# A change to a kernel

A Trainium2 kernel in raw Bass. Each change is traced through the code before it is run; then its result is given, and at the end why.

## The inputs

From the reference program:

~~~python
D_MODEL = 1024
BATCH = 1
SEQ = 512
DEPTH = 2
CTX_LEN = 256
GRID_W = 64
DEEPNORM_ALPHA = (2.0 * DEPTH) ** 0.25
DEEPNORM_BETA = (8.0 * DEPTH) ** -0.25
LN_EPS = 1e-6
SSD_HEAD_DIM = 64
D_SSD = D_MODEL
SSD_HEADS = D_SSD // SSD_HEAD_DIM
SSD_GROUPS = 4
SSD_HPG = SSD_HEADS // SSD_GROUPS
SSD_STATE = 128
SSD_CHUNK = 128
CONV_W = 5
CONV_CH = D_SSD + 2 * SSD_GROUPS * SSD_STATE
POOL_GROUPS = 4
POOL_CH = D_MODEL // 8
POOL_WINDOWS = (2, 4, 8, 16)
POOL_OUT = D_MODEL // POOL_GROUPS
PEER_HEADS = 8
N_KEYS = 128
N_EXPERTS = N_KEYS * N_KEYS
PEER_TOPK = 16
PEER_QDIM = 256
D_HALF = PEER_QDIM // 2
PEER_BLOCK = 128
COL_B = D_SSD
COL_C = COL_B + SSD_GROUPS * SSD_STATE
COL_DTF = COL_C + SSD_GROUPS * SSD_STATE
COL_DTB = COL_DTF + SSD_HEADS
SCAN_COLS = COL_DTB + SSD_HEADS
COL_Z = SCAN_COLS
COL_POOL = COL_Z + D_SSD
COL_GP = COL_POOL + POOL_GROUPS * POOL_CH
COL_GS = COL_GP + D_MODEL
W_IN_COLS = COL_GS + D_MODEL
~~~

The reference program's inputs, by name, type and shape:

~~~text
x: float32 [1, 512, 1024]
c: float32 [1, 1024]
ctx: float32 [1, 256, 1024]
c_ctx: float32 [1024]
w_mod: float32 [2, 1024, 6144]
b_mod: float32 [2, 6144]
w_in: float32 [2, 1024, 5664]
conv_w: float32 [2, 5, 2048]
conv_b: float32 [2, 2048]
a_log: float32 [2, 2, 16]
dt_bias: float32 [2, 2, 16]
d_skip: float32 [2, 16]
ssd_norm_g: float32 [2, 1024]
w_ssd_out: float32 [2, 1024, 1024]
pool_w: float32 [2, 4, 128, 256]
pool_scale: float32 [2, 1024]
w_o: float32 [2, 1024, 1024]
ln_g: float32 [2, 2, 1024]
ln_b: float32 [2, 2, 1024]
w_q: float32 [2, 1024, 2048]
sub_keys: float32 [2, 8, 2, 128, 128]
u_tab: float32 [2, 16384, 1024]
v_tab: float32 [2, 16384, 1024]
~~~

## The kernel

This version passes the check below. Parts that the changes do not touch are left out, as marked.

~~~python
from contextlib import ExitStack
import numpy as np
import concourse.bass as bass
from concourse import mybir
F32 = mybir.dt.float32
U32 = mybir.dt.uint32
F32R = mybir.dt.float32r
ALU = mybir.AluOpType
ACT = mybir.ActivationFunctionType
AX_X = mybir.AxisListType.X
LATENT, CONTEXT = 0, 1
P = 128
D = 1024
KT = D // P
# ... lines 15 to 18 left out
HEADS, HEAD_DIM, GROUPS = 16, 64, 4
HPG = HEADS // GROUPS
GW = HPG * HEAD_DIM
# ... lines 22 to 25 left out
PEER_HEADS, N_KEYS, TOPK = 8, 128, 16
# ... lines 27 to 30 left out
WIDE = 256
PC_CONV, PC_BIAS, PC_SCALE, PC_NORM, PC_N = 0, 80, 96, 104, 112
HR_ALOG, HR_BIAS, HR_SKIP, HR_N = 0, 32, 64, 80
W_SCAN, W_Z, W_POOL, W_GP, W_GS, W_SSD, W_O, W_Q, W_MOD = 0, 8, 12, 14, 18, 22, 26, 30, 38
N_MOD = 6 * D // WIDE
N_WIDE = W_MOD + N_MOD
WIDE_SLOTS = 3
# ... lines 38 to 42 left out
QUAD = P // NJ
# ... lines 44 to 46 left out
A_HT, A_XTOK, A_BT, A_CT, A_BTOK, A_ZS, A_HIN, A_SCR, A_ROWS = 0, 4096, 8192, 10240, 12288, 14336, 18432, 24576, 32000
# ... lines 48 to 50 left out
PRE_BLOCKS = {2: 22, 4: 6}
class Bag:
    pass
class Signal:
    def __init__(self, k, name):
        self.sem = k.ctx.enter_context(k.nc.semaphore(name))
        self.base = 0
    def at(self, n):
        return self.base + n
    def advance(self, n):
        self.base += n
def setup(nc, ctx, io):
    k = Bag()
    k.nc, k.ctx, k.io, k.wide_plan, k.wide_next = nc, ctx, io, [], 0
# ... lines 65 to 72 left out
    k.res = sb("residual", [P, 6, D])
# ... lines 74 to 77 left out
    k.gates = alias("pooled_gates", [P, 8, SEQ], "wide_high", dt=F32)
    k.rows = alias("norm_rows", [P, 2, D], "wide_high", NJ * D, dt=F32)
# ... lines 80 to 85 left out
    k.csil = sb("cond_silu", [P, KT, 32])
    k.pick = sb("pick_stream", [P, 2])
    k.hfin = sb("final_states", [P, 2, D])
    k.arena = sb("arena", [P, ARENA])
# ... lines 90 to 96 left out
    k.ps = ctx.enter_context(nc.psum_tensor("banks", [P, 8, BANK], F32))
# ... lines 98 to 100 left out
    k.mod_ready = Signal(k, "mod_ready")
    k.mod_used = Signal(k, "mod_used")
    k.mods_stored = Signal(k, "mods_stored")
    k.late_tokens = Signal(k, "late_tokens")
# ... lines 105 to 107 left out
    k.mod_moved = Signal(k, "mod_moved")
# ... lines 109 to 128 left out
    k.dt_vec = Signal(k, "dt_vec")
    k.dt_act = Signal(k, "dt_act")
    k.cum_ready = Signal(k, "cum_ready")
    k.xs_ready = Signal(k, "xs_ready")
    k.state_ready = Signal(k, "state_ready")
# ... lines 134 to 140 stand in the diff
    k.y_read = Signal(k, "y_read")
    k.inter_ready = Signal(k, "inter_ready")
# ... lines 143 to 174 left out
    k.decay_ready = Signal(k, "decay_ready")
# ... lines 176 to 192 left out
    out, at = [], 0
# ... lines 194 to 200 left out
def load_wides(k, sp, upto):
    upto = min(upto, len(k.wide_plan))
    while k.wide_next < upto:
        n = k.wide_next
        layer, block = k.wide_plan[n]
        if n >= WIDE_SLOTS:
            sp.wait_ge(k.wide_used.sem, n - WIDE_SLOTS + 1)
        sp.dma_start(k.wide[:, n % WIDE_SLOTS].rearrange("p t c -> p (t c)"),
                     k.io["wide"][layer, block]).then_inc(k.wide_landed[n % WIDE_SLOTS].sem, 16)
        k.wide_next += 1
def round_wides(k, act, last):
    while k.next_round <= last:
        n = k.next_round
        act.wait_ge(k.wide_landed[n % WIDE_SLOTS].sem, 16 * (n // WIDE_SLOTS + 1))
        if n - k.cut0 >= HI_SLOTS:
            act.wait_ge(k.wide_used.sem, n - HI_SLOTS + 1)
        for rows in HALVES:
# ... lines 218 to 220 left out
def cut_wides(k, engine, last, unit=None):
    unit = unit or k.nc.gpsimd
    for n in range(k.next_cut, last + 1):
        for half, rows in enumerate(HALVES):
# ... lines 225 to 238 left out
def finish_used(k, pe):
    if k.used_up:
        pe.drain().then_inc(k.wide_used.sem, k.used_up)
        k.used_up = 0
def product(k, pe, out, lhs, rhs, ready=None):
    nc = k.nc
    for kt in range(KT):
# ... lines 246 to 253 left out
        last = nc.tensor.matmul(out, ll, rh, start=False, stop=(kt == KT - 1))
    return last
def turn_tokens(k, pe, NT, tb):
    for kt in range(KT):
# ... lines 258 to 264 left out
    for kt in range(KT):
# ... lines 266 to 273 left out
def modulate_rest(k, dve, v, low, T):
    for kt in range(KT):
        dve.wait_ge(k.h_hi.sem, k.h_hi.at(kt + 1))
        k.nc.vector.tensor_tensor(low[:, kt, 0:T], v.hraw[:, kt % 2, 0:T], k.act_a[:, kt, 0:T].bitcast(F32),
                                  ALU.subtract).then_inc(k.h_ready.sem, 1)
def stage_mods(k):
    nc, io = k.nc, k.io
    cvec, brow, parts = carve(k, KT * 2, 2 * D, 2 * WIDE)
# ... lines 282 to 284 left out
    mods = more_mods(k, 0, 0, brow, parts, 0, 1, n_blk)
    with nc.Block() as block:
        @block.sync
        def _(sp):
# ... lines 289 to 296 left out
            for t in range(2):
                sp.dma_start(k.res[:, t], io["tokens"][t]).then_inc(k.loaded.sem, 16)
# ... lines 299 to 303 left out
        def _(act):
            act.wait_ge(k.cols_loaded.sem, 16)
            act.wait_ge(k.consts_set.sem, 1)
            nc.scalar.activation(k.csil[:, :, 0:2], cvec, ACT.Silu).then_inc(k.h_ready.sem, 1)
# ... lines 308 to 315 left out
        def _(pe):
            pe.wait_ge(k.h_ready.sem, 1)
            pe.wait_ge(k.bias_loaded.sem, 16)
            for i in range(mods.count + 1):
                mods.multiply(pe, i)
            finish_used(k, pe)
    k.loaded.advance(6 * 16)
    k.cols_loaded.advance(16)
    k.h_ready.advance(1)
# ... lines 325 to 336 stand in the diff
            sp.wait_ge(k.mod_kept.sem, kept0 + 16 * r)
        sp.dma_start(rows[0:1, 0:span], io["b_mod"][0:1, layer, cut]).then_inc(k.mod_bias.sem, 16)
    def keep(sp, r):
        cut = slice(first * WIDE + r * span, first * WIDE + (r + 1) * span)
        sp.wait_ge(k.mod_used.sem, used0 + (r + 1) * per)
        sp.dma_start(io["mods"][layer, :, cut], rows[0:2, 0:span]).then_inc(k.mod_kept.sem, 16)
    def multiply(pe, i):
# ... lines 344 to 383 stand in the diff
        x.advance(16 * rounds)
    k.cut0, k.next_round, k.next_cut = k.cut0 + count, k.next_round + count, k.next_cut + count
# ... lines 386 to 388 left out
    (_, xtok, BT, CT, Btok, zs, hin, scr, pcols, hrow, wdt, modc, dts) = carve(
        k, 8 * 512, 4 * D, 4 * 512, 4 * 512, 4 * 512, 4 * D, 6 * D, A_ROWS - A_SCR, PC_N, HR_N, KT * 32, 16, 4 * 288)
# ... lines 391 to 395 left out
    v.scr = scr
    v.raw_hin = hin
    v.dt, v.dta, v.e32, v.eac, v.dte, v.tmp32 = (r(dts[:, i * 128:(i + 1) * 128], 4) for i in range(6))
    v.cum = r(dts[:, 768:768 + 256], 4)
    v.ctot = r(dts[:, 1024:1024 + 128], 4)
# ... lines 401 to 404 left out
def stage_project(k, layer, stream, w0, full):
    nc, io = k.nc, k.io
    T = SEQ if stream == 0 else CTX_LEN
    NT, tb = T // P, (2 if stream == 0 else 0)
    v = mixer_views(k)
    upad = v.scr[:, 0:2 * 520].rearrange("p (a b) -> p a b", a=2)
    acc = v.scr[:, 1040:1040 + 1024].rearrange("p (a b) -> p a b", a=2)
    sx = v.scr[:, 2064:2064 + 1024].rearrange("p (a b) -> p a b", a=2)
# ... lines 413 to 419 stand in the diff
    decay = decay_steps(k, v, NT, 4)
    def sx_or_bt(m):
# ... lines 422 to 426 left out
    with nc.Block() as block:
        @block.sync
        def _(sp):
            sp.dma_start(v.modc, mods[0:2 * D].rearrange("(a t p) -> p a t", a=2, p=P),
                         allow_slow_non_contiguous=True).then_inc(k.cols_loaded.sem, 16)
# ... lines 432 to 442 stand in the diff
            turn_tokens(k, pe, NT, tb)
            def turn(m):
# ... lines 445 to 492 left out
        def _(act):
# ... lines 494 to 505 left out
            for m in range(SCAN_TILES + 1):
                if m % 2 == 0 and 2 <= m:
                    round_wides(k, act, w0 + min(m // 2 + 1, last_cut))
                if m < SCAN_TILES:
# ... lines 510 to 512 left out
                    nc.scalar.copy(upad[:, m % 2, 2:2 + T], k.ps[:, (2 + m) % 4, 0:T]).then_inc(k.padded.sem, 1)
# ... lines 514 to 522 left out
            nc.scalar.copy(dt_parts, k.ps[:, 6, 0:T]).then_inc(k.dt_moved.sem, 1)
            for n in range(zg):
# ... lines 525 to 527 left out
                nc.scalar.activation(v.zs[:, n % NT, (n // NT) * WIDE:(n // NT + 1) * WIDE],
                                     k.ps[:, n % 4, 0:WIDE], ACT.Silu).then_inc(k.z_done.sem, 1)
# ... lines 530 to 586 left out
def decay_steps(k, v, NT, bank):
    nc = k.nc
    nt = slice(0, NT)
    dt = v.dt[:, nt]
    vec0, act0, cum0 = k.dt_vec.base, k.dt_act.base, k.cum_ready.base
    def biased(dve):
# ... lines 593 to 595 left out
        nc.vector.scalar_tensor_tensor(v.e32[:, nt], dt, -1.0, dt, ALU.mult, ALU.min).then_inc(k.dt_vec.sem, 1)
    def logs(act):
        act.wait_ge(k.dt_vec.sem, vec0 + 1)
        nc.scalar.activation(v.e32[:, nt], v.e32[:, nt], ACT.Exp)
        nc.scalar.activation(v.hrow[:, HR_ALOG:HR_ALOG + 32], v.hrow[:, HR_ALOG:HR_ALOG + 32], ACT.Exp)
        act.drain()
        nc.scalar.activation(v.tmp32[:, nt], v.e32[:, nt], ACT.Ln, bias=k.ones[:, 0:1]).then_inc(k.dt_act.sem, 1)
    def steps(dve):
        dve.wait_ge(k.dt_act.sem, act0 + 1)
# ... lines 605 to 611 stand in the diff
            for d in range(2):
                nc.tensor.matmul(k.ps[:, bank, t * 64 + d * 16:t * 64 + d * 16 + 16], k.tri[:, d],
                                 v.dta[:, t, d * 16:d * 16 + 16], start=True, stop=True)
            last = nc.tensor.matmul(k.ps[:, bank, t * 64 + 32:t * 64 + 64], k.ones[:], v.dta[:, t],
                                    start=True, stop=True)
        last.then_inc(k.cum_ready.sem, 1)
    def rests(dve):
# ... lines 619 to 631 stand in the diff
    s = Bag()
    s.biased, s.logs, s.steps, s.sums, s.rests, s.decays, s.weights = biased, logs, steps, sums, rests, decays, weights
    k.dt_vec.advance(3)
# ... lines 635 to 641 stand in the diff
    v = mixer_views(k)
    xs = v.scr[:, 0:2 * D].rearrange("p (a b) -> p a b", a=2)
    hsum = v.scr[:, 2 * D:3 * D]
    ctx = stream == 1
    cum_rows = v.scr[0:32, 3 * D + 512:3 * D + 512 + T].rearrange("p (t c) -> p t c", t=NT)
    kept0 = k.cum_kept.base
# ... lines 648 to 654 stand in the diff
            if mods:
                mods.load(sp, 0)
            if rows:
                sp.wait_ge(k.cum_moved.sem, k.cum_moved.at(1))
                sp.dma_start(io["cum"].rearrange("t r c -> r t c")[:, 0:NT], cum_rows).then_inc(k.cum_kept.sem, 16)
# ... lines 660 to 666 stand in the diff
        def _(dve):
            heads = lambda ap: ap.rearrange("p (h e) -> p h e", h=HEADS)
            def scale_x(n):
                d, t, _ = steps[n]
# ... lines 671 to 695 left out
        def _(act):
            if rows:
                act.wait_ge(k.cum_turned.sem, k.cum_turned.at(1))
                nc.scalar.copy(cum_rows, k.ps[0:32, 0, 0:T].rearrange("p (t c) -> p t c", t=NT)).then_inc(k.cum_moved.sem, 1)
# ... lines 700 to 702 left out
        def _(pe):
# ... lines 704 to 709 left out
            for n, (d, t, o) in enumerate(steps):
# ... lines 711 to 713 left out
                for g in range(GROUPS):
                    last = nc.tensor.matmul(k.ps[:, 2 + 2 * (n % 2) + g // 2, (g % 2) * GW:(g % 2 + 1) * GW],
# ... lines 716 to 722 stand in the diff
    for s in (k.xs_ready, k.state_ready, k.state_added):
        s.advance(len(steps))
    if rows:
        k.cum_turned.advance(1)
# ... lines 727 to 733 stand in the diff
    ctx = stream == 1
    v = mixer_views(k)
    s = v.scr
    cbm = s[:, 0:1024].rearrange("p (d c) -> p d c", d=2)
    cum_rows = s[:, 1024:3072].rearrange("p (a h c) -> p a h c", a=4, h=HPG)
    m_buf = s[:, 3072:5120].rearrange("p (a h c) -> p a h c", a=4, h=HPG)
# ... lines 740 to 743 left out
    ss = v.e32[:, :, 0:GROUPS]
    heads = lambda ap: ap.rearrange("p (h e) -> p h e", h=HEADS)
    units = [(t, d, g) for t in range(NT) for d in range(2) for g in range(GROUPS)]
    order = lambda d, t: t if d == 0 else NT - 1 - t
    inters = [(t, d) for t in range(NT) for d in range(2) if not (ctx and order(d, t) == 0)]
# ... lines 749 to 754 stand in the diff
            def scale_x(t):
                if t >= 2:
                    pool.wait_ge(k.y_ready.sem, k.y_ready.at(t - 1))
                for dd in range(2):
                    pool.tensor_tensor(heads(xd[:, t % 2, dd]), heads(v.xtok[:, t]),
                                       bc(v.dt[:, t, dd * 16:dd * 16 + 16], [P, HEADS, HEAD_DIM]), ALU.mult) \
                        .then_inc(k.xd_ready.sem, 1)
            for t in range(NT):
# ... lines 763 to 775 stand in the diff
                t, d, g = units[n]
                pe.wait_ge(k.m_ready.sem, k.m_ready.at(n + 1))
# ... lines 778 to 795 left out
            for n, (t, d, g) in enumerate(units):
                if d == 1 and g == 0 and t + 1 < NT:
                    both(t + 1)
                if g == 3 - d and (t, d) in inters:
# ... lines 800 to 804 left out
                    for gg in range(GROUPS):
                        last = nc.tensor.matmul(k.ps[:, INT + gg // 2, (gg % 2) * GW:(gg % 2 + 1) * GW],
# ... lines 807 to 812 stand in the diff
            def squares(t):
                act.wait_ge(k.gated.sem, k.gated.at(t + 1))
                for g in range(GROUPS):
                    nc.scalar.activation(sq, v.zs[:, t, g * GW:(g + 1) * GW], ACT.Square,
# ... lines 817 to 822 stand in the diff
                    if (dd, gg) == (1, GROUPS - 1):
                        act.wait_ge(k.y_ready.sem, k.y_ready.at(tt + 1))
                    else:
# ... lines 826 to 839 stand in the diff
        def _(dve):
            def add_y(t):
# ... lines 842 to 864 left out
            def gate(t):
                dve.drain()
                nc.vector.tensor_tensor(v.zs[:, t], v.zs[:, t], ysum, ALU.mult).then_inc(k.gated.sem, 1)
            mask(0, 0)
            for n, (t, d, g) in enumerate(units):
# ... lines 870 to 878 stand in the diff
                    mask(t, 1)
# ... lines 880 to 892 left out
            gate(NT - 1)
# ... lines 894 to 900 stand in the diff
    k.group_summed.advance(n - NT)
# ... lines 902 to 907 stand in the diff
    nc.vector.bn_stats(stats[:, 0:6], row[:, 0:512])
# ... lines 909 to 920 left out
def output_order(NT):
    early = [(q, t) for q in range(2) for t in range(NT)]
    late = [(2, 0), (2, 1), (3, 0)] + [x for t in range(2, NT) for x in ((2, t), (3, t - 1))] + [(3, NT - 1)]
    return early + late
def stage_merge(k, layer, stream, w0):
    nc, io = k.nc, k.io
# ... lines 927 to 929 left out
    ROWS, COLS = (SEQ // GRID_W, GRID_W) if grid else (1, CTX_LEN)
# ... lines 931 to 953 left out
    n_wide = 18
    mods = io["mods"][layer, stream]
    with nc.Block() as block:
        @block.sync
        def _(sp):
            sp.dma_start(pool_w, io["pool_w"][layer]).then_inc(k.loaded.sem, 16)
            ic = (io["icnt_grid"] if grid else io["icnt_line"])
            sp.dma_start(icnt, ic.unsqueeze(0).to_broadcast([P, 4, T])).then_inc(k.loaded.sem, 16)
            for dst, src in ((g1row, mods[2 * D:3 * D]), (lng, io["ln_g"][layer, 0]), (lnb, io["ln_b"][layer, 0])):
                sp.dma_start(dst, src.unsqueeze(0).to_broadcast([P, D])).then_inc(k.loaded.sem, 16)
# ... lines 964 to 1033 left out
        def _(act):
# ... lines 1035 to 1042 left out
            for g in range(4):
# ... lines 1044 to 1046 left out
                nc.scalar.copy(mixed[:, g, 0:T], k.ps[:, g % 2, 0:T]).then_inc(k.pin_copied.sem, 1)
                if g < NT:
                    squares(g)
            nc.scalar.activation(rms[:, 0:NT], v.e32[:, 0:NT, 0:GROUPS], ACT.Sqrt, bias=k.eps[:],
                                 scale=1.0 / GW).then_inc(k.rms_ready.sem, 1)
# ... lines 1052 to 1064 left out
            for kt in range(KT):
                act.wait_ge(k.yt_turned.sem, k.yt_turned.at(kt + 1))
                nc.scalar.activation(k.act_a[:, kt, 0:T], k.ps[:, 6 + kt % 2, 0:T], ACT.Copy,
                                     scale=v.pcols[:, PC_NORM + kt:PC_NORM + kt + 1]).then_inc(k.y_hi.sem, 1)
            for m in range(8):
# ... lines 1070 to 1072 left out
                nc.scalar.copy(k.act_c[:, m, 0:T], merged[:, m, 0:T]).then_inc(k.merged_hi.sem, 1)
# ... lines 1074 to 1080 left out
        def _(dve):
# ... lines 1082 to 1088 left out
            for g, win in enumerate(POOL_WINDOWS):
# ... lines 1090 to 1125 left out
                rows = lambda ap: ap.rearrange("p (r c) -> p r c", r=ROWS)
# ... lines 1127 to 1138 left out
            for t in range(NT):
                y = v.zs[:, t].rearrange("p (g c) -> p g c", g=GROUPS)
                nc.vector.tensor_tensor(y, y, bc(rinv[:, t], [P, GROUPS, GW]), ALU.mult).then_inc(k.yn_ready.sem, 1)
            for m in range(8):
                dve.wait_ge(k.yp_proj.sem, k.yp_proj.at(m + 1))
                dve.wait_ge(k.gp_sig.sem, k.gp_sig.at(m + 1))
                nc.vector.scalar_tensor_tensor(merged[:, m, 0:T], k.ps[:, 4 + m % 2, 0:T],
                                               v.pcols[:, PC_SCALE + m:PC_SCALE + m + 1], sig[:, m % 2, 0:T],
                                               ALU.mult, ALU.mult).then_inc(k.merged0.sem, 1)
# ... lines 1148 to 1154 left out
            def merged_rest(m):
                dve.wait_ge(k.merged_hi.sem, k.merged_hi.at(m + 1))
                nc.vector.tensor_tensor(k.act_e[:, m, 0:T], merged[:, m, 0:T], k.act_c[:, m, 0:T].bitcast(F32),
                                        ALU.subtract).then_inc(k.merged_lo.sem, 1)
# ... lines 1159 to 1168 left out
            for n, (q, t) in enumerate(output_order(NT)):
# ... lines 1170 to 1172 left out
                nc.vector.tensor_tensor(tmp[:, 0:WIDE], k.ps[:, n % 4, 0:WIDE], g1row[:, quarter], ALU.mult).then_inc(k.mix_read.sem, 1)
# ... lines 1174 to 1186 left out
    for x in (k.mix_proj, k.mix_read):
        x.advance(4 * NT)
# ... lines 1189 to 1195 stand in the diff
    s = v.scr
    ld = k.loaded.base
    tiles = k.arena[:, A_HT:A_HT + 4096].rearrange("p (m c) -> p m c", m=X_TILES)
# ... lines 1199 to 1205 left out
    pc = k.arena[:, A_HT:A_HT + ROWS * SW].rearrange("p (r c) -> p r c", r=ROWS)
    rc = k.arena[:, A_HT + 640:A_HT + 640 + 1536].rearrange("p (r c) -> p r c", r=24)
    icnt = v.raw_hin[:, 0:2048].rearrange("p (g c) -> p g c", g=4)
    pool_w = v.raw_hin[:, 2048:3072].rearrange("p (g c) -> p g c", g=4)
    part = v.raw_hin[:, 3072:4096].rearrange("p (a c) -> p a c", a=2)
# ... lines 1211 to 1217 stand in the diff
            for m in range(X_TILES):
# ... lines 1219 to 1225 stand in the diff
                sp.dma_start(v.CT[:, m], io["pre_scan"][X_TILES + B_TILES + m]).then_inc(k.reloaded[2].sem, 16)
            for b in range(4):
                for pair in range(2):
                    sp.dma_start(v.zs[:, 2 * pair:2 * pair + 2, b * WIDE:(b + 1) * WIDE],
                                 io["pre_z"][2 * b + pair].rearrange("p (t c) -> p t c", t=2)).then_inc(k.reloaded[2].sem, 16)
# ... lines 1231 to 1247 stand in the diff
        @block.tensor
        def _(pe):
# ... lines 1250 to 1255 left out
            for m in range(X_TILES + B_TILES):
# ... lines 1257 to 1262 left out
                    pe.wait_ge(k.turn_copied.sem, k.turn_copied.at(m - 3))
                for t in range(NT):
# ... lines 1265 to 1274 stand in the diff
                mix(2 * g + 1)
                if g == 0:
                    pe.wait_ge(k.turn_copied.sem, k.turn_copied.at(X_TILES + B_TILES))
                    decay.sums(pe)
        @block.scalar
        def _(act):
            for g in range(4):
                act.dma_start(mixed[:, g], io["pre_pool"][g]).then_inc(k.reloaded[4].sem, 16)
            act.dma_start(icnt, io["icnt_grid"].unsqueeze(0).to_broadcast([P, 4, SEQ])).then_inc(k.loaded.sem, 16)
            act.dma_start(v.hrow, io["hrows"][layer:layer + 1].to_broadcast([P, HR_N])).then_inc(k.loaded.sem, 16)
            act.dma_start(v.dt, io["pre_dt"].rearrange("p (t c) -> p t c", c=32)).then_inc(k.loaded.sem, 16)
            act.dma_start(v.pcols, io["pcols"][layer]).then_inc(k.loaded.sem, 16)
            act.dma_start(pool_w, io["pool_w"][layer]).then_inc(k.loaded.sem, 16)
            for m in range(X_TILES + B_TILES):
                act.wait_ge(k.turned.sem, k.turned.at(m + 1))
                dst = (v.xtok[:, :, m * P:(m + 1) * P] if m < X_TILES
# ... lines 1291 to 1300 stand in the diff
            nc.vector.memset(ra, 0.0)
            dve.wait_ge(k.reloaded[4].sem, G + 64)
            dve.wait_ge(k.loaded.sem, ld + 80)
            def join(m):
# ... lines 1305 to 1309 left out
                nc.vector.scalar_tensor_tensor(part[:, m % 2], k.ps[:, 4 + m % 2], v.pcols[:, PC_SCALE + m:PC_SCALE + m + 1],
                                               sig[:, m], ALU.mult, ALU.mult).then_inc(k.part_ready.sem, 1)
# ... lines 1312 to 1332 left out
    for x in (k.turned, k.turn_copied):
        x.advance(X_TILES + B_TILES)
# ... lines 1335 to 1341 stand in the diff
    v = mixer_views(k)
    tiles = k.arena[:, A_HT:A_HT + X_TILES * T].rearrange("p (m c) -> p m c", m=X_TILES)
    decay = decay_steps(k, v, NT, 6)
# ... lines 1345 to 1347 left out
    with nc.Block() as block:
        @block.sync
        def _(sp):
            sp.dma_start(v.hrow, io["hrows"][layer:layer + 1].to_broadcast([P, HR_N])).then_inc(k.loaded.sem, 16)
# ... lines 1352 to 1373 left out
        def _(act):
            decay.logs(act)
            for m in range(M):
# ... lines 1377 to 1379 left out
                nc.scalar.copy(dst, k.ps[:, m % 4, 0:T].rearrange("p (t c) -> p t c", c=P)).then_inc(k.turn_copied.sem, 1)
# ... lines 1381 to 1393 left out
def box_means(k, dve, plane, win, ROWS, COLS, across, down, icnt, tmp):
    nc = k.nc
    rows = lambda ap: ap.rearrange("p (r c) -> p r c", r=ROWS)
# ... lines 1397 to 1419 left out
    nc.vector.tensor_tensor(plane, tmp, plane, ALU.subtract).then_inc(k.mixed_ready.sem, 1)
def stage_finish(k, layer, w0):
    nc, io = k.nc, k.io
# ... lines 1423 to 1436 left out
    n_wide = 8
    mods = io["mods"][layer, LATENT]
    P0, G0 = k.reloaded[0].base, k.reloaded[1].base
    with nc.Block() as block:
        @block.sync
        def _(sp):
# ... lines 1443 to 1446 left out
            for dst, src in ((g1row, mods[2 * D:3 * D]), (lng, io["ln_g"][layer, 0]), (lnb, io["ln_b"][layer, 0])):
                sp.dma_start(dst, src.unsqueeze(0).to_broadcast([P, D])).then_inc(k.loaded.sem, 16)
# ... lines 1449 to 1485 left out
        def _(act):
            nc.scalar.activation(rms[:, 0:NT], v.e32[:, 0:NT, 0:GROUPS], ACT.Sqrt, bias=k.eps[:],
                                 scale=1.0 / GW).then_inc(k.rms_ready.sem, 1)
            round_wides(k, act, w0)
            for kt in range(KT):
                act.wait_ge(k.yt_turned.sem, k.yt_turned.at(kt + 1))
                nc.scalar.activation(k.act_a[:, kt, 0:T], k.ps[:, 6 + kt % 2, 0:T], ACT.Copy,
                                     scale=v.pcols[:, PC_NORM + kt:PC_NORM + kt + 1]).then_inc(k.y_hi.sem, 1)
            round_wides(k, act, w0 + 1)
            for m in range(8):
# ... lines 1496 to 1498 left out
                nc.scalar.copy(k.act_c[:, m, 0:T], merged[:, m, 0:T]).then_inc(k.merged_hi.sem, 1)
# ... lines 1500 to 1506 left out
        def _(dve):
# ... lines 1508 to 1510 left out
            for t in range(NT):
                y = v.zs[:, t].rearrange("p (g c) -> p g c", g=GROUPS)
                nc.vector.tensor_tensor(y, y, bc(rinv[:, t], [P, GROUPS, GW]), ALU.mult).then_inc(k.yn_ready.sem, 1)
# ... lines 1514 to 1590 left out
    at = [0]
# ... lines 1592 to 1645 left out
        nc.scalar.activation(raw, tv, ACT.Exp, bias=nmax, accum_out=esum).then_inc(k.soft_done.sem, 1)
# ... lines 1647 to 1693 left out
def weave(*threads):
    heads = [[next(g, None), n, g] for n, g in enumerate(threads)]
    while True:
# ... lines 1697 to 1699 left out
        first = min(live, key=lambda h: (h[0], h[1]))
        first[0] = next(first[2], None)
def stage_peer(k, layer, stream, w0, last_stage, ahead=False):
    nc, io = k.nc, k.io
# ... lines 1704 to 1708 left out
    mods = io["mods"][layer, stream]
# ... lines 1710 to 1746 left out
    with nc.Block() as block:
# ... lines 1748 to 1811 left out
        def _(dve):
            def queries():
# ... lines 1814 to 1903 left out
        def _(act):
            def queries():
# ... lines 1906 to 1930 left out
            def project():
# ... lines 1932 to 1946 left out
                for e in range(ITEMS):
                    yield item_at(e + 1) + 0.5
                    act.wait_ge(k.pre["proj"].sem, pre0["proj"] + e + 1)
                    bank = k.ps[:, 5 + e % 2, 0:AT]
# ... lines 1951 to 1979 left out
            def retrieve():
# ... lines 1981 to 1987 left out
                for u in range(UNITS):
                    t = u // PEER_HEADS
                    for q in range(RANKS):
# ... lines 1991 to 2000 left out
                        for j in range(NJ):
                            last = nc.scalar.activation(v.lhs[:, g % 4, j], c.masked[:, q * NJ + j], ACT.Copy,
                                                        scale=c.gel[:, a + j:a + j + 1])
# ... lines 2004 to 2015 left out
        def _(pe):
            def queries():
# ... lines 2018 to 2032 left out
                for i, (m, lo, hi) in enumerate(passes):
# ... lines 2034 to 2040 left out
                    if m % 2 == 0 and lo == 0:
                        pe.wait_ge(k.wide_landed[n % WIDE_SLOTS].sem, 16 * (n // WIDE_SLOTS + 1))
# ... lines 2043 to 2083 left out
            def project():
# ... lines 2085 to 2107 left out
                for e in range(1, ITEMS):
# ... lines 2109 to 2112 left out
                    if e % 2 == 1:
                        pe.wait_ge(k.wide_landed[n % WIDE_SLOTS].sem, 16 * (n // WIDE_SLOTS + 1))
# ... lines 2115 to 2133 left out
            def copies(t):
# ... lines 2135 to 2138 left out
                for j in range(NJ):
                    for half in range(2):
# ... lines 2141 to 2146 left out
                        for quarter in range(4):
                            tokens = slice(t * P + j * QUAD, t * P + (j + 1) * QUAD)
# ... lines 2149 to 2153 left out
            def retrieve():
# ... lines 2155 to 2157 left out
                for u in range(UNITS):
                    t = u // PEER_HEADS
                    a = 2 * (t % 2)
                    first, final = u % PEER_HEADS == 0, u % PEER_HEADS == PEER_HEADS - 1
# ... lines 2162 to 2191 left out
        for name, count in (("turn", KT), ("h", KT), ("proj", ITEMS), ("evac", ITEMS), ("pad", 1), ("conv", PRE_SCAN),
                            ("out", ITEMS)):
# ... lines 2194 to 2211 left out
def build(nc, io):
    with ExitStack() as ctx:
        k = setup(nc, ctx, io)
        plan = k.wide_plan
        blocks = lambda layer, *spans: [(layer, b) for a, z in spans for b in range(a, z)]
        queries = (W_Q, W_MOD)
# ... lines 2218 to 2241 stand in the diff
    n = w.shape[1] // WIDE
    return w.reshape(KT, P, n, WIDE).transpose(2, 1, 0, 3).reshape(n, P, KT * WIDE)
# ... lines 2244 to 2247 left out
def kernel(x, c, ctx, c_ctx, w_mod, b_mod, w_in, conv_w, conv_b, a_log, dt_bias, d_skip,
# ... lines 2249 to 2286 left out
    io = {}
    for name, a in arrays.items():
        arrays[name] = np.ascontiguousarray(a)
        io[name] = nc.dram_tensor(f"in_{name}", a.shape, F32, kind="ExternalInput").ap()
    io["mods"] = nc.dram_tensor("mod_rows", (DEPTH, 2, 6 * D), F32, kind="Internal").ap()
    for name, tiles in (("pre_scan", SCAN_TILES), ("pre_z", 8), ("pre_pool", 4), ("pre_gp", 8), ("pre_gs", 8), ("pre_part", 8)):
        io[name] = nc.dram_tensor(name, (tiles, P, SEQ), F32, kind="Internal").ap()
    io["cum"] = nc.dram_tensor("cum_rows", (4, 32, P), F32, kind="Internal").ap()
# ... lines 2295 to 2299 left out
~~~

## The check

Each version is built for the chip and then run in the instruction-level simulator with its race detector on. The run must end, and the outputs must be finite and agree with the reference within bounds. A version can fail by a data race, a semaphore race, a deadlock, NaN or inf, wrong values, a read of memory that it has not written, or a refusal by the build. The simulator fills memory that was never written with NaN and refuses most reads of bytes that still belong to an earlier tile.

## Change 1, to the kernel above

~~~diff
--- before.py
+++ after.py
@@ -134,7 +134,6 @@
     k.state_added = Signal(k, "state_added")
     k.cb_ready = Signal(k, "cb_ready")
     k.cb_masked = Signal(k, "cb_masked")
-    k.seg_ready = Signal(k, "seg_ready")
     k.m_ready = Signal(k, "m_ready")
     k.group_summed = Signal(k, "group_summed")
     k.y_ready = Signal(k, "y_ready")
@@ -325,12 +324,13 @@
     k.taken, k.second_half = -1, 0
     k.consts_set.advance(1)
     return n_blk
-def more_mods(k, layer, first, rows, parts, w0, rounds, per):
+def more_mods(k, layer, first, rows, parts, w0, rounds, per, alone=False):
     nc, io = k.nc, k.io
     ready0, used0, bias0, kept0 = k.mod_ready.base, k.mod_used.base, k.mod_bias.base, k.mod_kept.base
     parts0, moved0 = k.mod_parts.base, k.mod_moved.base
     parts = parts.rearrange("p (a c) -> p a c", a=2)
     span, count = per * WIDE, rounds * per
+    bank = (lambda i: 7) if alone else (lambda i: 6 + i % 2)
     def load(sp, r):
         cut = slice(first * WIDE + r * span, first * WIDE + (r + 1) * span)
         if r:
@@ -344,40 +344,46 @@
         if i < count:
             n = w0 + i
             pe.wait_ge(k.wide_landed[n % WIDE_SLOTS].sem, 16 * (n // WIDE_SLOTS + 1))
-            if i >= 2:
+            if i >= 2 and not alone:
                 pe.wait_ge(k.mod_used.sem, used0 + i - 1)
             for kt in range(KT):
                 q = kt % 4
-                last = nc.tensor.matmul(k.ps[32 * q:32 * q + 32, 6 + i % 2, 0:WIDE], k.csil[:, kt],
+                last = nc.tensor.matmul(k.ps[32 * q:32 * q + 32, bank(i), 0:WIDE], k.csil[:, kt],
                                         k.wide[:, n % WIDE_SLOTS, kt], start=(kt < 4), stop=(kt >= 4))
                 signal_used(k, last)
             last.then_inc(k.mod_parts.sem, 1)
             k.used_up += 1
-        if i >= 1:
+        if i >= 1 and not alone:
             combine(pe, i - 1)
     def combine(pe, i):
+        if alone and i >= 1:
+            pe.wait_ge(k.mod_used.sem, used0 + i)
         if i % per == 0:
             pe.wait_ge(k.mod_bias.sem, bias0 + 16 * (i // per + 1))
         pe.wait_ge(k.mod_moved.sem, moved0 + i + 1)
-        out = k.ps[0:2, 6 + i % 2, WIDE:2 * WIDE]
+        out = k.ps[0:2, bank(i), WIDE:2 * WIDE]
         nc.tensor.matmul(out, k.pick[:], parts[:, i % 2], start=True, stop=False)
         nc.tensor.matmul(out, k.ones[0:1, 0:2], rows[0:1, (i % per) * WIDE:(i % per + 1) * WIDE], start=False, stop=True) \
             .then_inc(k.mod_ready.sem, 1)
     def take(act, i):
+        move(act, i)
+        if i >= 1:
+            copy_out(act, i - 1)
+    def move(act, i):
         if i < count:
             act.wait_ge(k.mod_parts.sem, parts0 + i + 1)
             if i >= 2:
                 act.wait_ge(k.mod_ready.sem, ready0 + i - 1)
-            nc.scalar.copy(parts[:, i % 2], k.ps[:, 6 + i % 2, 0:WIDE]).then_inc(k.mod_moved.sem, 1)
-        if i >= 1:
-            last = i - 1
-            act.wait_ge(k.mod_ready.sem, ready0 + last + 1)
-            nc.scalar.copy(rows[0:2, (last % per) * WIDE:(last % per + 1) * WIDE], k.ps[0:2, 6 + last % 2, WIDE:2 * WIDE]) \
-                .then_inc(k.mod_used.sem, 1)
+            nc.scalar.copy(parts[:, i % 2], k.ps[:, bank(i), 0:WIDE]).then_inc(k.mod_moved.sem, 1)
+    def copy_out(act, last):
+        act.wait_ge(k.mod_ready.sem, ready0 + last + 1)
+        nc.scalar.copy(rows[0:2, (last % per) * WIDE:(last % per + 1) * WIDE], k.ps[0:2, bank(last), WIDE:2 * WIDE]) \
+            .then_inc(k.mod_used.sem, 1)
     def done(sp):
         sp.wait_ge(k.mod_kept.sem, kept0 + 16 * rounds)
     m = Bag()
     m.load, m.keep, m.multiply, m.take, m.done, m.count = load, keep, multiply, take, done, count
+    m.combine, m.move, m.copy_out = combine, move, copy_out
     for x in (k.mod_ready, k.mod_used, k.mod_parts, k.mod_moved):
         x.advance(count)
     for x in (k.mod_bias, k.mod_kept):
@@ -413,7 +419,7 @@
     dt_parts = v.scr[:, 3088:3088 + T]
     mods = io["mods"][layer, stream]
     n_wide = 12 if full else 8
-    last_cut = n_wide - 1 if layer == 0 else n_wide
+    last_cut = n_wide - 1
     hT = lambda kt, cut=slice(0, T): (k.act_a[:, kt, cut], k.act_d[:, kt, cut])
     ld = k.loaded.base
     zg = 4 * NT if full else 0
@@ -432,11 +438,13 @@
             sp.dma_start(v.pcols, io["pcols"][layer]).then_inc(k.loaded.sem, 16)
             sp.dma_start(v.hrow, io["hrows"][layer:layer + 1].to_broadcast([P, HR_N])).then_inc(k.loaded.sem, 16)
             sp.dma_start(v.wdt, io["w_dt"][layer]).then_inc(k.loaded.sem, 16)
+            load_wides(k, sp, w0 + 6)
+            if stream == CONTEXT:
+                for t in range(2, 6):
+                    sp.dma_start(k.res[:, t], io["tokens"][t]).then_inc(k.late_tokens.sem, 16)
             load_wides(k, sp, w0 + n_wide + WIDE_SLOTS)
             sp.wait_ge(k.loaded.sem, ld + 48)
             if stream == CONTEXT:
-                for t in range(2, 6):
-                    sp.dma_start(k.res[:, t], io["tokens"][t]).then_inc(k.late_tokens.sem, 16)
                 sp.wait_ge(k.late_tokens.sem, 64)
         @block.tensor
         def _(pe):
@@ -605,7 +613,7 @@
         nc.vector.scalar_tensor_tensor(dt, dt, 0.0, v.tmp32[:, nt], ALU.max, ALU.add)
         dve.drain()
         ea = v.hrow[:, HR_ALOG:HR_ALOG + 32].unsqueeze(1).to_broadcast([P, NT, 32])
-        nc.vector.scalar_tensor_tensor(v.dta[:, nt], dt, -1.0, ea, ALU.mult, ALU.mult).then_inc(k.dt_vec.sem, 1)
+        nc.vector.tensor_tensor(v.dta[:, nt], dt, ea, ALU.mult).then_inc(k.dt_vec.sem, 1)
     def sums(pe):
         pe.wait_ge(k.dt_vec.sem, vec0 + 2)
         for t in range(NT):
@@ -619,13 +627,13 @@
         dve.wait_ge(k.cum_ready.sem, cum0 + 1)
         nc.vector.tensor_copy(v.cum[:, nt], k.ps[:, bank, 0:NT * 64].rearrange("p (t c) -> p t c", c=64))
         dve.drain()
-        nc.vector.tensor_tensor(v.e32[:, nt], v.cum[:, nt, 32:64], v.cum[:, nt, 0:32], ALU.subtract) \
+        nc.vector.tensor_tensor(v.e32[:, nt], v.cum[:, nt, 0:32], v.cum[:, nt, 32:64], ALU.subtract) \
             .then_inc(k.dt_vec.sem, 1)
     def decays(act):
         act.wait_ge(k.dt_vec.sem, vec0 + 3)
         nc.scalar.activation(v.tmp32[:, nt], v.e32[:, nt], ACT.Exp)
-        nc.scalar.activation(v.eac[:, nt], v.cum[:, nt, 0:32], ACT.Exp)
-        nc.scalar.activation(v.ctot[:, nt], v.cum[:, nt, 32:64], ACT.Exp).then_inc(k.dt_act.sem, 1)
+        nc.scalar.activation(v.eac[:, nt], v.cum[:, nt, 0:32], ACT.Exp, scale=-1.0)
+        nc.scalar.activation(v.ctot[:, nt], v.cum[:, nt, 32:64], ACT.Exp, scale=-1.0).then_inc(k.dt_act.sem, 1)
     def weights(dve):
         dve.wait_ge(k.dt_act.sem, act0 + 2)
         nc.vector.tensor_tensor(v.dte[:, nt], v.tmp32[:, nt], dt, ALU.mult)
@@ -635,7 +643,7 @@
     k.dt_act.advance(2)
     k.cum_ready.advance(1)
     return s
-def stage_states(k, layer, stream, w0=None, rows=True):
+def stage_states(k, layer, stream, w0=None, rows=True, mod_layer=0, first=0, count=0):
     nc, io = k.nc, k.io
     T = SEQ if stream == 0 else CTX_LEN
     NT = T // P
@@ -648,7 +656,8 @@
     steps = [(d, t, o) for d in range(2)
              for o, t in enumerate(range(NT) if d == 0 else reversed(range(NT)))
              if ctx or o < NT - 1]
-    mods = more_mods(k, layer, 8, k.gates[:].rearrange("p a c -> p (a c)"), v.scr[:, 3 * D:3 * D + 512], w0, 1, 16) if w0 is not None else None
+    mods = more_mods(k, mod_layer, first, k.gates[:].rearrange("p a c -> p (a c)"), v.scr[:, 3 * D:3 * D + 512], w0, 1, count) if count else None
+    each = 3 if ctx else 1
     with nc.Block() as block:
         @block.sync
         def _(sp):
@@ -660,7 +669,6 @@
             if mods:
                 load_wides(k, sp, w0 + mods.count + WIDE_SLOTS)
                 mods.keep(sp, 0)
-                mods.done(sp)
             if rows:
                 sp.wait_ge(k.cum_kept.sem, kept0 + 16)
         @block.vector
@@ -716,7 +724,7 @@
                                             v.Btok[:, t, g * P:(g + 1) * P], xs[:, n % 2, g * GW:(g + 1) * GW],
                                             start=True, stop=True)
                 last.then_inc(k.state_ready.sem, 1)
-                for i in range(2 + 3 * n, 5 + 3 * n if n < len(steps) - 1 else mods.count + 1) if mods else ():
+                for i in range(2 + each * n, 2 + each * (n + 1) if n < len(steps) - 1 else mods.count + 1) if mods else ():
                     mods.multiply(pe, i)
             if mods:
                 finish_used(k, pe)
@@ -727,7 +735,7 @@
         k.cum_moved.advance(1)
         k.cum_kept.advance(16)
     return w0 + mods.count if mods else None
-def stage_outputs(k, stream, squares_here):
+def stage_outputs(k, stream, squares_here, w0, mod_layer, first, count):
     nc, io = k.nc, k.io
     T = SEQ if stream == 0 else CTX_LEN
     NT = T // P
@@ -749,6 +757,11 @@
     per = 2 * GROUPS
     Y, INT, CB = (0, 2), 4, 6
     row0 = [x.base for x in k.sums_landed]
+    gates = k.gates[:].rearrange("p a c -> p (a c)")
+    mods = more_mods(k, mod_layer, first, gates[:, 4096 - count * WIDE:4096], k.arena[:, A_BTOK:A_BTOK + 512],
+                     w0, 1, count, alone=True)
+    turns = {4 * i: i for i in range(count)}
+    turns[len(units) - 1] = count
     with nc.Block() as block:
         @block.gpsimd
         def _(pool):
@@ -763,13 +776,19 @@
                 scale_x(t)
         @block.sync
         def _(sp):
+            mods.load(sp, 0)
             for n, (t, d, g) in enumerate(units):
+                if n >= 12 and n % 4 == 0:
+                    load_wides(k, sp, w0 + n // 4 - 2 + WIDE_SLOTS)
                 if n >= 4:
-                    sp.wait_ge(k.seg_ready.sem, k.seg_ready.at(n - 3))
+                    sp.wait_ge(k.decay_ready.sem, k.decay_ready.at(n - 3))
                 h0 = d * 16 + g * HPG
                 sp.dma_start(cum_rows[:, n % 4].rearrange("p h c -> p (h c)"),
                              io["cum"][t, h0:h0 + HPG].rearrange("h c -> (h c)").unsqueeze(0).to_broadcast([P, HPG * P])) \
                     .then_inc(k.sums_landed[n % 4].sem, 16)
+            load_wides(k, sp, w0 + count + WIDE_SLOTS)
+            mods.keep(sp, 0)
+            mods.done(sp)
         @block.tensor
         def _(pe):
             def intra(n):
@@ -807,6 +826,13 @@
                                                 v.CT[:, gg, t * P:(t + 1) * P], h_in[:, gg * GW:(gg + 1) * GW],
                                                 start=True, stop=True)
                     last.then_inc(k.inter_ready.sem, 1)
+                if n in turns:
+                    i = turns[n]
+                    if i >= 1:
+                        mods.combine(pe, i - 1)
+                    mods.multiply(pe, i)
+                    if i == count:
+                        finish_used(k, pe)
                 intra(n)
         @block.scalar
         def _(act):
@@ -817,6 +843,11 @@
                                          accum_out=ss[:, t, g:g + 1])
                     act.drain()
             for n, (t, d, g) in enumerate(units):
+                if n in turns and turns[n] >= 1:
+                    i = turns[n]
+                    mods.move(act, i - 1)
+                    if i >= 2:
+                        mods.copy_out(act, i - 2)
                 act.wait_ge(k.sums_landed[n % 4].sem, row0[n % 4] + 16 * (n // 4 + 1))
                 if n >= 4:
                     tt, dd, gg = units[n - 4]
@@ -826,14 +857,12 @@
                         act.wait_ge(k.group_summed.sem, k.group_summed.at(n - 3 - tt))
                 for h in range(HPG):
                     col = d * 16 + g * HPG + h
-                    last = nc.scalar.activation(m_buf[:, n % 4, h], cum_rows[:, n % 4, h], ACT.Relu,
+                    last = nc.scalar.activation(m_buf[:, n % 4, h], cum_rows[:, n % 4, h], ACT.Exp,
                                                 bias=v.cum[:, t, col:col + 1], scale=-1.0)
-                last.then_inc(k.seg_ready.sem, 1)
-                act.drain()
-                nc.scalar.activation(m_buf[:, n % 4], m_buf[:, n % 4], ACT.Exp, scale=-1.0) \
-                    .then_inc(k.decay_ready.sem, 1)
+                last.then_inc(k.decay_ready.sem, 1)
                 if squares_here and (d, g) == (1, GROUPS - 1) and t >= 1:
                     squares(t - 1)
+            mods.copy_out(act, count - 1)
             if squares_here:
                 squares(NT - 1)
         @block.vector
@@ -870,9 +899,9 @@
                 if (d, g) == (0, 1) and t >= 1:
                     add_y(t - 1)
                 dve.wait_ge(k.decay_ready.sem, k.decay_ready.at(n + 1))
-                nc.vector.tensor_tensor(m_buf[:, n % 4], m_buf[:, n % 4],
-                                        cbm[:, d, g * P:(g + 1) * P].unsqueeze(1).to_broadcast([P, HPG, P]),
-                                        ALU.mult).then_inc(k.m_ready.sem, 1)
+                nc.vector.scalar_tensor_tensor(m_buf[:, n % 4], m_buf[:, n % 4], 1.0,
+                                               cbm[:, d, g * P:(g + 1) * P].unsqueeze(1).to_broadcast([P, HPG, P]),
+                                               ALU.min, ALU.mult).then_inc(k.m_ready.sem, 1)
                 if (d, g) == (0, 2) and t >= 1:
                     add_inter(t - 1, 1)
                 if (d, g) == (0, 3):
@@ -894,7 +923,7 @@
     n = len(units)
     for x in k.sums_landed:
         x.advance(16 * (n // 4))
-    for x in (k.seg_ready, k.decay_ready, k.m_ready):
+    for x in (k.decay_ready, k.m_ready):
         x.advance(n)
     for x in (k.y_ready, k.y_read, k.gated, k.cb_ready, k.cb_masked):
         x.advance(NT)
@@ -902,6 +931,7 @@
     k.xd_ready.advance(2 * NT)
     for x in (k.inter_ready, k.inter_read):
         x.advance(len(inters))
+    return w0 + count
 def layer_norm(k, dve, row, stats, g_row, b_row, n):
     nc = k.nc
     dve.drain()
@@ -1189,7 +1219,7 @@
     for x in (k.var_ready, k.std_ready, k.yn_ready):
         x.advance(NT)
     return w0 + n_wide
-def stage_reload(k, layer, w0):
+def stage_reload(k, layer):
     nc, io = k.nc, k.io
     NT, ROWS, COLS = SEQ // P, SEQ // GRID_W, GRID_W
     v = mixer_views(k)
@@ -1211,7 +1241,6 @@
     sig = k.gates
     decay = decay_steps(k, v, NT, 0)
     X, B, C, Z, G = (x.base for x in k.reloaded)
-    mods = more_mods(k, 1, 0, v.raw_hin[:, 4096:6144], s[:, 6912:7424], w0, 1, 8)
     with nc.Block() as block:
         @block.sync
         def _(sp):
@@ -1219,7 +1248,6 @@
                 sp.dma_start(tiles[:, m], io["pre_scan"][m]).then_inc(k.reloaded[0].sem, 16)
             for m in range(B_TILES):
                 sp.dma_start(v.BT[:, m], io["pre_scan"][X_TILES + m]).then_inc(k.reloaded[1].sem, 16)
-            mods.load(sp, 0)
             for m in range(8):
                 sp.dma_start(sig[:, m], io["pre_gp"][m]).then_inc(k.reloaded[3].sem, 16)
             for m in range(B_TILES):
@@ -1231,17 +1259,8 @@
             def store(m):
                 sp.wait_ge(k.part_ready.sem, k.part_ready.at(m + 1))
                 sp.dma_start(io["pre_part"][m], part[:, m % 2]).then_inc(k.part_kept[m % 2].sem, 16)
-            load_wides(k, sp, w0 + 6)
-            store(0)
-            store(1)
-            load_wides(k, sp, w0 + mods.count)
-            store(2)
-            store(3)
-            load_wides(k, sp, w0 + mods.count + WIDE_SLOTS)
-            mods.keep(sp, 0)
-            for m in range(4, 8):
+            for m in range(8):
                 store(m)
-            mods.done(sp)
             sp.wait_ge(k.reloaded[2].sem, C + 16 * (B_TILES + 8))
             for i in range(2):
                 sp.wait_ge(k.part_kept[i].sem, k.part_kept[i].at(64))
@@ -1265,10 +1284,6 @@
                     last = nc.tensor.transpose(k.ps[:, m % 4, t * P:(t + 1) * P], src[:, t * P:(t + 1) * P], k.ident[:])
                 last.then_inc(k.turned.sem, 1)
             for g in range(4):
-                for i in range(3 * g, min(3 * g + 3, mods.count + 1)):
-                    mods.multiply(pe, i)
-                if g == 2:
-                    finish_used(k, pe)
                 if g == 0:
                     pe.wait_ge(k.loaded.sem, ld + 80)
                 mix(2 * g)
@@ -1291,10 +1306,7 @@
                        else v.Btok[:, :, (m - X_TILES) * P:(m - X_TILES + 1) * P])
                 nc.scalar.copy(dst, k.ps[:, m % 4].rearrange("p (t c) -> p t c", c=P)).then_inc(k.turn_copied.sem, 1)
             decay.logs(act)
-            for i in range(mods.count + 1):
-                mods.take(act, i)
-                if i == 5:
-                    decay.decays(act)
+            decay.decays(act)
         @block.vector
         def _(dve):
             nc.vector.memset(pa, 0.0)
@@ -1335,7 +1347,6 @@
     k.mixed_ready.advance(4)
     for x in (k.yp_proj, k.part_ready):
         x.advance(8)
-    return w0 + mods.count
 def stage_return(k, layer):
     nc, io = k.nc, k.io
     T, NT = CTX_LEN, CTX_LEN // P
@@ -2218,24 +2229,24 @@
         mixer = ((W_SCAN, W_POOL), (W_POOL, W_GP), (W_GS, W_SSD), (W_GP, W_GS), (W_SSD, W_Q))
         early, late = (W_MOD, W_MOD + 8), (W_MOD + 8, N_WIDE)
         plan += blocks(0, early, *mixer[:1], late, *mixer[1:], queries, (W_SCAN, W_SSD))
-        plan += blocks(1, early, late) + blocks(0, (W_SSD, W_Q), queries)
-        plan += blocks(1, (W_SCAN, W_SCAN + PRE_BLOCKS[4]), *mixer, queries)
+        plan += blocks(1, early, (W_MOD + 8, W_MOD + 16)) + blocks(0, (W_SSD, W_Q), queries)
+        plan += blocks(1, (W_SCAN, W_SCAN + PRE_BLOCKS[4]), *mixer[:1], (W_MOD + 16, N_WIDE), *mixer[1:], queries)
         w = stage_mods(k)
         w = stage_project(k, 0, CONTEXT, w, True)
-        w = stage_states(k, 0, CONTEXT, w)
-        stage_outputs(k, CONTEXT, False)
+        w = stage_states(k, 0, CONTEXT, w, mod_layer=0, first=8, count=12)
+        w = stage_outputs(k, CONTEXT, False, w, 0, 20, 4)
         w = stage_merge(k, 0, CONTEXT, w)
         w = stage_peer(k, 0, CONTEXT, w, False, ahead=True)
-        w = stage_reload(k, 0, w)
-        w = stage_states(k, 1, LATENT, w)
-        stage_outputs(k, LATENT, True)
+        stage_reload(k, 0)
+        w = stage_states(k, 0, LATENT, w, mod_layer=1, first=0, count=8)
+        w = stage_outputs(k, LATENT, True, w, 1, 8, 8)
         w = stage_finish(k, 0, w)
         w = stage_peer(k, 0, LATENT, w, False, ahead=True)
         stage_return(k, 1)
         stage_states(k, 1, CONTEXT, rows=False)
         w = stage_project(k, 1, LATENT, w, True)
         stage_states(k, 1, LATENT)
-        stage_outputs(k, LATENT, False)
+        w = stage_outputs(k, LATENT, False, w, 1, 16, 8)
         w = stage_merge(k, 1, LATENT, w)
         stage_peer(k, 1, LATENT, w, True)
 def wide_blocks(w):
~~~

### Trace

1. The hunks, in order.
- `seg_ready` is removed.
- `more_mods` gains `alone` (bank 7 only) and splits `take` into `move` and `copy_out`.
- `stage_project`: `last_cut` becomes `n_wide - 1`, and the late tokens are loaded earlier.
- `decay_steps`: the signs of `dta` and `cum` are flipped.
- `stage_states`: new mod arguments, `each`, and no `mods.done`.
- `stage_outputs`: carries mods (rows in `k.gates`, parts at `A_BTOK`), uses one Exp per head, and the mask multiply gains `ALU.min`.
- `stage_reload` loses its mods.
- `build` has a new plan and new calls.

2. Signs. Old: `dta = -dt*ea`. New: `dt*ea`, so `cum' = -cum`. The new `e32` is `cum'[0:32] - cum'[32:64]`, which equals the old `ctot - cum`. `eac` and `ctot` take Exp with `scale=-1.0`, so they equal the old values. Old segment: `exp(-relu(cum_p - row))`. New: `min(exp(cum'_p - row'), 1)` = `min(exp(row - cum_p), 1)`. For row - cum_p <= 0 both give the exponential; otherwise both give 1. The rows come from `v.cum` through DRAM; their transpose is in left-out lines, but the old bias and rows shared a sign and still do. Values agree.

3. Can the unclamped Exp hurt? On the anti-causal side the argument is positive, up to a chunk's sum of dt*exp(a_log) over 128 tokens. Above about 88 the fp32 result is inf. `ALU.min` with 1.0 runs before `ALU.mult`, so inf becomes 1 and meets the mask's zero. No inf*0 is formed and no inf reaches a matmul. An intermediate inf in `m_buf` is possible if the inputs are large; the input distribution is left out. This stays a residual risk.

4. Ordering of the shortened decay. The SP waits `decay_ready.at(n - 3)` before refilling slot n%4. At n=4 that is unit 0's last Exp, the last reader of `cum_rows[:, 0]`; ScalarE is strict FIFO. The DVE waits `decay_ready.at(n + 1)` before reading all four heads, and the increment sits on the fourth. The removed drain stood between Relu and Exp on the same bytes; that dependency is gone. The reuse of `m_buf` still waits on `group_summed` or `y_ready`. Advance by n matches one increment per unit. Closed.

5. Is bank 7 shared unsafely inside `more_mods(alone=True)`? Turn 0: PE multiply(0) writes bank 7, columns 0:256. Turn 1 (n=4): ACT move(0) waits `mod_parts` 1 and copies; PE combine(0) waits `mod_moved` 1, writes columns 256:512, then runs multiply(1). Would ACT copy_out(0) read bank 7 during multiply(1)? It runs at ACT turn 2, after move(1), which waits `mod_parts` 2, thus after multiply(1) completes. PE's next access is combine(1), which waits both `mod_used` 1 (copy_out(0)) and `mod_moved` 2. The access alternates strictly.

6. Last turn, latent: `turns[31] = 8`. ACT runs move(7), then copy_out(6); PE runs combine(7) after `mod_used` 7 and `mod_moved` 8; multiply(8) issues nothing, then `finish_used`. copy_out(7) after the loop waits `mod_ready` 8. Context: turns 0, 4, 8, 12 and 15 do the same with count 4. The `has_written` bits: combine's start clears quadrant 0 only after the multiply group has ended, and the two combine matmuls are adjacent. Per the Trainium skill's PSUM page only an open group would be harmed, and none is open.

7. Other users of bank 7: `Y, INT, CB = (0, 2), 4, 6`. Y takes 0 to 3 and INT takes 4 and 5. CB holds four groups of 128 columns, 512 in all, one bank. The matmul writing CB is in left-out lines; the printed size asks for bank 6 alone.

8. Can the turns deadlock? PE at unit 4i waits ACT's move(i-1), which precedes ACT's own unit 4i. PE got there after intra(4i-1), which needed only ACT unit 4i-1. ACT's move(i-1) needs PE's turn i-1, four units back. No cycle.

9. Wide loads. On entry blocks w0 to w0+2 are loaded by the previous `load_wides(... + WIDE_SLOTS)`. SP at n=12 loads block w0+3, needing `wide_used` w0+1, raised no later than multiply(1) at PE unit 4. multiply(3) at unit 12 reads it. At n=28 block w0+7 needs w0+5 uses, signalled through multiply(5) at PE unit 20; multiply(7) is at unit 28. SP runs ahead only up to four units and PE at 20 needs no row beyond those already issued. The final load needs w0+count, met by `finish_used` at unit 31 (15 in context). Closed.

10. Does dropping `mods.done` expose the kept rows? States rows: context `gates[0:3072]`, latent `gates[0:2048]`. Outputs rows: context `gates[3072:4096]`, latent `gates[2048:4096]`. Disjoint. The outputs' `done` waits kept0+16, where kept0 already counts the states' 16. The semaphore reaches that total only when both DMAs have fully incremented. No intermediate value is awaited, which heeds the DMA page's shared-semaphore warning. Both DRAM ranges are then complete before merge or peer reads them.

11. Parts at `arena[:, A_BTOK:A_BTOK+512]`: `Btok` is read by state matmuls in the previous block; among the printed outputs reads are `v.CT`, `xtok`, `zs` and `hin`, and none is of `Btok`. First write is move(0), all 128 partitions, before combine reads them. Lines 740 to 743 place `xd`, unseen; 4096 floats do not fit in the 2048 of `Btok`. Rows: bias lands in `rows[0:1]` before combine, and copy_out fills both rows before `keep`.

12. States schedule. Context has 4 steps, `each`=3: 2..4, 5..7, 8..10, 11..12 for count 12. Latent has 6 steps, `each`=1: 2 to 6, then 7..8 for count 8. Each index is met once, as multiply(count) performs the final combine.

13. Plan. Layer 0 late is 16 blocks = 12 + 4, mods 8..19 and 20..23. Layer 1: 8 (first 0) + 8 (first 8), then after project's 12 scan/z blocks come `(W_MOD + 16, N_WIDE)`, 8 with first 16, before merge. w passes through in that order. Project's extra pre-cut for layer 1 would now hit a mod block; `last_cut = n_wide - 1` removes it, and `next_round` skips 8 to merge's first block. Consistent.

14. Reload. ACT runs logs then decays directly; decays waits `dt_vec` 3, fed by DVE rests after PE sums, which no longer depends on mods. Every mod wait leaves together with its work. Late tokens: four DMAs to `res[:, 2:6]`, still awaited at 64; only the issue order moves.

15. Weighing. No certain fault appears. The riskiest new access is ACT's copy_out from bank 7 beside PE's next multiply, closed by `mod_parts` in move and `mod_used` in combine. The leftover doubts are an intermediate inf from the unclamped Exp, and the left-out lines. The forecast is a pass.

Verdict before the run: it passes the check (chance of passing: 72 in 100).

### Result

The version produced NaN or inf.

~~~text
NonfiniteError: dt.float32@arena_65_set+25600:[[33896, 128], [1, 128]]_acted has 7769 nonfinite elements, 47.418212890625%
~~~

## Trying a fix

Step 3 found it: offset 25600 is `A_SCR` + 1024, the `cum_rows` head that the unclamped Exp reads, and 7769 of its 16384 results are nonfinite. `ALU.min` comes too late. The clamp must precede Exp; Relu can use the available bias only with the old signs.

~~~diff
--- before.py
+++ after.py
@@ -614,5 +614,5 @@
         dve.drain()
         ea = v.hrow[:, HR_ALOG:HR_ALOG + 32].unsqueeze(1).to_broadcast([P, NT, 32])
-        nc.vector.tensor_tensor(v.dta[:, nt], dt, ea, ALU.mult).then_inc(k.dt_vec.sem, 1)
+        nc.vector.scalar_tensor_tensor(v.dta[:, nt], dt, -1.0, ea, ALU.mult, ALU.mult).then_inc(k.dt_vec.sem, 1)
     def sums(pe):
         pe.wait_ge(k.dt_vec.sem, vec0 + 2)
@@ -628,11 +628,11 @@
         nc.vector.tensor_copy(v.cum[:, nt], k.ps[:, bank, 0:NT * 64].rearrange("p (t c) -> p t c", c=64))
         dve.drain()
-        nc.vector.tensor_tensor(v.e32[:, nt], v.cum[:, nt, 0:32], v.cum[:, nt, 32:64], ALU.subtract) \
+        nc.vector.tensor_tensor(v.e32[:, nt], v.cum[:, nt, 32:64], v.cum[:, nt, 0:32], ALU.subtract) \
             .then_inc(k.dt_vec.sem, 1)
     def decays(act):
         act.wait_ge(k.dt_vec.sem, vec0 + 3)
         nc.scalar.activation(v.tmp32[:, nt], v.e32[:, nt], ACT.Exp)
-        nc.scalar.activation(v.eac[:, nt], v.cum[:, nt, 0:32], ACT.Exp, scale=-1.0)
-        nc.scalar.activation(v.ctot[:, nt], v.cum[:, nt, 32:64], ACT.Exp, scale=-1.0).then_inc(k.dt_act.sem, 1)
+        nc.scalar.activation(v.eac[:, nt], v.cum[:, nt, 0:32], ACT.Exp)
+        nc.scalar.activation(v.ctot[:, nt], v.cum[:, nt, 32:64], ACT.Exp).then_inc(k.dt_act.sem, 1)
     def weights(dve):
         dve.wait_ge(k.dt_act.sem, act0 + 2)
@@ -858,7 +858,9 @@
                 for h in range(HPG):
                     col = d * 16 + g * HPG + h
-                    last = nc.scalar.activation(m_buf[:, n % 4, h], cum_rows[:, n % 4, h], ACT.Exp,
-                                                bias=v.cum[:, t, col:col + 1], scale=-1.0)
-                last.then_inc(k.decay_ready.sem, 1)
+                    nc.scalar.activation(m_buf[:, n % 4, h], cum_rows[:, n % 4, h], ACT.Relu,
+                                         bias=v.cum[:, t, col:col + 1], scale=-1.0)
+                act.drain()
+                nc.scalar.activation(m_buf[:, n % 4], m_buf[:, n % 4], ACT.Exp, scale=-1.0) \
+                    .then_inc(k.decay_ready.sem, 1)
                 if squares_here and (d, g) == (1, GROUPS - 1) and t >= 1:
                     squares(t - 1)
~~~

Relu makes every segment argument nonnegative, so Exp with `scale=-1.0` cannot overflow; the later `ALU.min` changes nothing. The drain orders the two passes, and `decay_ready` after Exp still covers the refill of `cum_rows`, so `seg_ready` stays out. The modulation work in bank 7, its rows and its block schedule stay as changed. They ran little or not at all before the failure, and overlap with buffers on left-out lines is the main remaining risk. Chance of passing: 74 in 100.

The patched version passed the check.

The run passed with Relu ahead of Exp, so the infinity is no longer formed: the patch cures the fault. It does not test each hunk alone, and the patched version was not run on a chip. It gives up the single Exp pass per head and the positive `cum`, and keeps `seg_ready` out and all the moved modulation work. `ALU.min` with 1.0 is left without a purpose.

## Why change 1 failed

The deciding rule is the check's: a version fails by NaN or inf, and here it counted the infinity at the activation that formed it, before the mask could discard the element. Before the change, Relu ahead of Exp with `scale=-1.0` kept every argument at or below zero. By the code, `min` turns a large or infinite value into 1 before the mask multiplies, so a chip would likely give right values (not run).

The trace in hindsight. Step 3 reached the place and closed it wrongly. It wrote "inf becomes 1 and meets the mask's zero" and "An intermediate inf in `m_buf` is possible if the inputs are large", then called this a residual risk; step 15 forecast a pass. Harmlessness downstream was taken as enough, though the check counted the infinity at the activation that made it. Step 3 named the limit of about 88 but did not set the likely size of the sum against it. Over a gap of up to 127 tokens, an average `dt*ea` of 88.7 / 127, about 0.70 per token, already overflows the corner, and nothing printed bounds it there. Step 2's algebra holds for the final values but says nothing about the intermediate range. The patched version passed with the bank 7 work as the change made it, so no second fault showed behind the first.

To carry over. When a clamp moves from before an Exp to after it, bound the Exp's argument over every element, including those a mask later discards, because this check rejects an infinity at the activation that forms it.
